# A change to a kernel

A Trainium2 kernel in raw Bass for eight cores. Each change is traced through the code before it is run; then its result is given, and at the end why.

## The reference

~~~python
import jax, jax.numpy as jnp
from jax import lax
import numpy as np
D_MODEL = 1024
BATCH = 8
SEQ = 2048
DEPTH = 2
GRID_W = 64
CTX_LEN = 256
N_HEADS = 8
HEAD_DIM = 64
ATTN_W = N_HEADS * HEAD_DIM
CONV_W = 512
CONV_K = 3
NA_ROWS = 8
NA_COLS = 16
D_FF = 2816
N_EXPERTS = 8
TOP_K = 2
N_DENSE = (DEPTH + 1) // 2
N_MOE = DEPTH // 2
PROJ_W = 3 * ATTN_W + 3 * CONV_W
EPS = 1e-6
NEG_INF = -1e30
kernel_name = "hybrid_natten_shortconv_moe_dit_block"
def rmsnorm(x, g):
    xf = x.astype(jnp.float32)
    y = xf * lax.rsqrt(jnp.mean(xf * xf, axis=-1, keepdims=True) + EPS)
    return y.astype(x.dtype) * g
def modulate(x, g, shift, scale):
    return rmsnorm(x, g) * (1 + scale) + shift
def heads(t):
    return t.reshape(*t.shape[:-1], N_HEADS, HEAD_DIM)
def split_proj(p):
    a, cw = ATTN_W, CONV_W
    q = p[..., :a]
    k = p[..., a:2 * a]
    v = p[..., 2 * a:3 * a]
    bg = p[..., 3 * a:3 * a + cw]
    cg = p[..., 3 * a + cw:3 * a + 2 * cw]
    u = p[..., 3 * a + 2 * cw:]
    return q, k, v, bg, cg, u
def neighbourhood_attention(q, k, v, k_ctx, v_ctx, rpb):
    b, s, h, dh = q.shape
    rows = s // GRID_W
    kh = min(NA_ROWS, rows)
    scale = dh ** -0.5
    q = q.reshape(b, rows, GRID_W, h, dh)
    k = k.reshape(b, rows, GRID_W, h, dh)
    v = v.reshape(b, rows, GRID_W, h, dh)
    r = jnp.arange(rows)
    row_start = jnp.clip(r - kh // 2, 0, rows - kh)
    key_rows = row_start[:, None] + jnp.arange(kh)[None, :]
    k_rows = k[:, key_rows]
    v_rows = v[:, key_rows]
    col = jnp.arange(GRID_W)
    col_start = jnp.clip(col - NA_COLS // 2, 0, GRID_W - NA_COLS)
    in_win = (col[None, :] >= col_start[:, None]) & (col[None, :] < col_start[:, None] + NA_COLS)
    dr = key_rows - r[:, None]
    dc = jnp.clip(col[None, :] - col[:, None], -(NA_COLS - 1), NA_COLS - 1)
    bias = rpb[:, (dr + NA_ROWS - 1)[:, None, :, None], (dc + NA_COLS - 1)[None, :, None, :]]
    s_loc = jnp.einsum('brchd,briwhd->bhrciw', q, k_rows).astype(jnp.float32) * scale + bias[None].astype(jnp.float32)
    s_loc = jnp.where(in_win[:, None, :], s_loc, NEG_INF)
    s_ctx = jnp.einsum('brchd,blhd->bhrcl', q, k_ctx).astype(jnp.float32) * scale
    n_loc = kh * GRID_W
    p = jax.nn.softmax(jnp.concatenate([s_loc.reshape(b, h, rows, GRID_W, n_loc), s_ctx], axis=-1), axis=-1).astype(v.dtype)
    p_loc = p[..., :n_loc].reshape(b, h, rows, GRID_W, kh, GRID_W)
    p_ctx = p[..., n_loc:]
    o = jnp.einsum('bhrciw,briwhd->brchd', p_loc, v_rows) + jnp.einsum('bhrcl,blhd->brchd', p_ctx, v_ctx)
    return o.reshape(b, s, h * dh)
def context_attention(q, k, v):
    b, l, h, dh = q.shape
    s = jnp.einsum('blhd,bmhd->bhlm', q, k).astype(jnp.float32) * (dh ** -0.5)
    p = jax.nn.softmax(s, axis=-1).astype(v.dtype)
    return jnp.einsum('bhlm,bmhd->blhd', p, v).reshape(b, l, h * dh)
def short_conv(u, bg, cg, w_conv):
    s = u.shape[1]
    z = jnp.pad(cg * u, ((0, 0), (CONV_K // 2, CONV_K // 2), (0, 0)))
    y = z[:, 0:s] * w_conv[0]
    for tap in range(1, CONV_K):
        y = y + z[:, tap:tap + s] * w_conv[tap]
    return bg * y
def merge_branches(h, y_attn, y_conv, w_attn_out, w_conv_out, w_gate, b_gate, w_out):
    gates = jax.nn.sigmoid(h @ w_gate + b_gate)
    merged = gates[..., :D_MODEL] * (y_attn @ w_attn_out) + gates[..., D_MODEL:] * (y_conv @ w_conv_out)
    return merged @ w_out
def swiglu(h, wg, wu, wd):
    return (jax.nn.silu(h @ wg) * (h @ wu)) @ wd
def moe_swiglu(h, w_router, w_exp_gate, w_exp_up, w_exp_down):
    logits = (h @ w_router).astype(jnp.float32)
    top_val, top_idx = lax.top_k(logits, TOP_K)
    top_p = jax.nn.softmax(top_val, axis=-1)
    combine = jnp.einsum('...k,...ke->...e', top_p, jax.nn.one_hot(top_idx, N_EXPERTS, dtype=jnp.float32)).astype(h.dtype)
    y = combine[..., 0:1] * swiglu(h, w_exp_gate[0], w_exp_up[0], w_exp_down[0])
    for e in range(1, N_EXPERTS):
        y = y + combine[..., e:e + 1] * swiglu(h, w_exp_gate[e], w_exp_up[e], w_exp_down[e])
    return y
def setup_inputs(seed: int = 0) -> dict:
    key = jax.random.key(seed)
    ks = jax.random.split(key, 26)
    f32 = jnp.float32
    D = D_MODEL
    def nrm(k, shape, scale):
        return jax.random.normal(k, shape, f32) * scale
    return {
        "x": nrm(ks[0], (BATCH, SEQ, D), 1.0),
        "c": nrm(ks[1], (BATCH, D), 1.0),
        "ctx": nrm(ks[2], (BATCH, CTX_LEN, D), 1.0),
        "c_ctx": nrm(ks[3], (D,), 1.0),
        "w_ada": nrm(ks[4], (DEPTH, D, 6 * D), 0.5 * D ** -0.5),
        "b_ada": nrm(ks[5], (DEPTH, 6 * D), 0.02),
        "norm_mix": 1.0 + nrm(ks[6], (DEPTH, D), 0.02),
        "norm_ffn": 1.0 + nrm(ks[7], (DEPTH, D), 0.02),
        "w_in": nrm(ks[8], (DEPTH, D, PROJ_W), D ** -0.5),
        "w_conv": nrm(ks[9], (DEPTH, CONV_K, CONV_W), CONV_K ** -0.5),
        "rpb": nrm(ks[10], (DEPTH, N_HEADS, 2 * NA_ROWS - 1, 2 * NA_COLS - 1), 0.2),
        "w_attn_out": nrm(ks[11], (DEPTH, ATTN_W, D), ATTN_W ** -0.5),
        "w_conv_out": nrm(ks[12], (DEPTH, CONV_W, D), CONV_W ** -0.5),
        "w_gate": nrm(ks[13], (DEPTH, D, 2 * D), D ** -0.5),
        "b_gate": nrm(ks[14], (DEPTH, 2 * D), 0.02),
        "w_out": nrm(ks[15], (DEPTH, D, D), D ** -0.5),
        "w_ffn_gate": nrm(ks[16], (N_DENSE, D, D_FF), D ** -0.5),
        "w_ffn_up": nrm(ks[17], (N_DENSE, D, D_FF), D ** -0.5),
        "w_ffn_down": nrm(ks[18], (N_DENSE, D_FF, D), D_FF ** -0.5),
        "w_router": nrm(ks[19], (N_MOE, D, N_EXPERTS), D ** -0.5),
        "w_exp_gate": nrm(ks[20], (N_MOE, N_EXPERTS, D, D_FF), D ** -0.5),
        "w_exp_up": nrm(ks[21], (N_MOE, N_EXPERTS, D, D_FF), D ** -0.5),
        "w_exp_down": nrm(ks[22], (N_MOE, N_EXPERTS, D_FF, D), D_FF ** -0.5),
        "norm_final": 1.0 + nrm(ks[23], (D,), 0.02),
    }
def reference(x, c, ctx, c_ctx, w_ada, b_ada, norm_mix, norm_ffn, w_in, w_conv, rpb,
              w_attn_out, w_conv_out, w_gate, b_gate, w_out, w_ffn_gate, w_ffn_up, w_ffn_down,
              w_router, w_exp_gate, w_exp_up, w_exp_down, norm_final):
    s_lat = x.shape[1]
    cond_lat = jax.nn.silu(c)
    cond_ctx = jax.nn.silu(c_ctx)
    for l in range(DEPTH):
        last = l == DEPTH - 1
        mod_lat = (cond_lat @ w_ada[l] + b_ada[l])[:, None, :]
        mod_ctx = cond_ctx @ w_ada[l] + b_ada[l]
        sh1, sc1, g1, sh2, sc2, g2 = jnp.split(mod_lat, 6, axis=-1)
        sh1c, sc1c, g1c, sh2c, sc2c, g2c = jnp.split(mod_ctx, 6, axis=-1)
        h = modulate(x, norm_mix[l], sh1, sc1)
        hc = modulate(ctx, norm_mix[l], sh1c, sc1c)
        q, k, v, bg, cg, u = split_proj(h @ w_in[l])
        if last:
            kv_c = hc @ w_in[l][:, ATTN_W:3 * ATTN_W]
            k_c, v_c = kv_c[..., :ATTN_W], kv_c[..., ATTN_W:]
        else:
            q_c, k_c, v_c, bg_c, cg_c, u_c = split_proj(hc @ w_in[l])
        y_attn = neighbourhood_attention(heads(q), heads(k), heads(v), heads(k_c), heads(v_c), rpb[l])
        y_conv = short_conv(u, bg, cg, w_conv[l])
        x = x + g1 * merge_branches(h, y_attn, y_conv, w_attn_out[l], w_conv_out[l], w_gate[l], b_gate[l], w_out[l])
        if not last:
            yc_attn = context_attention(heads(q_c), heads(k_c), heads(v_c))
            yc_conv = short_conv(u_c, bg_c, cg_c, w_conv[l])
            ctx = ctx + g1c * merge_branches(hc, yc_attn, yc_conv, w_attn_out[l], w_conv_out[l], w_gate[l], b_gate[l], w_out[l])
        h = modulate(x, norm_ffn[l], sh2, sc2)
        if not last:
            h = jnp.concatenate([h, modulate(ctx, norm_ffn[l], sh2c, sc2c)], axis=1)
        if l % 2 == 0:
            y = swiglu(h, w_ffn_gate[l // 2], w_ffn_up[l // 2], w_ffn_down[l // 2])
        else:
            y = moe_swiglu(h, w_router[l // 2], w_exp_gate[l // 2], w_exp_up[l // 2], w_exp_down[l // 2])
        x = x + g2 * y[:, :s_lat]
        if not last:
            ctx = ctx + g2c * y[:, s_lat:]
    return rmsnorm(x, norm_final)
~~~

## The kernel

This version passes the check below. Parts that the changes do not touch are left out, as marked.

~~~python
from contextlib import ExitStack
import numpy as np
import concourse.bass as bass
import concourse.mybir as mybir
from concourse.bass_utils import run_bass_kernel_spmd
F32 = mybir.dt.float32
BF16 = mybir.dt.bfloat16
I32 = mybir.dt.int32
AF = mybir.ActivationFunctionType
ALU = mybir.AluOpType
AX = mybir.AxisListType
D = 1024
S_LAT = 2048
L_CTX = 256
T_ALL = S_LAT + L_CTX
# ... lines 16 to 18 left out
TILES = [(0, 512), (512, 512), (1024, 512), (1536, 512), (2048, 256)]
# ... lines 20 to 25 left out
TL_ALL = [0, 1, 2, 3, 4]
class Sig:
    def __init__(self, nc, stack, book, name, step=1):
        self.sem = stack.enter_context(nc.semaphore("s_" + name))
# ... lines 30 to 34 left out
    def tick(self, *key):
        self.n += self.step
        self.new[key] = self.n
        return self.step
# ... lines 39 to 48 left out
    def wait_ge(self, sig, *key):
        v = sig.at(*key)
        if self.seen.get(sig, 0) < v:
            self.e.wait_ge(sig.sem, v)
            self.seen[sig] = v
    def wait_all(self, sig):
        v = sig.total()
        if self.seen.get(sig, 0) < v:
            self.e.wait_ge(sig.sem, v)
            self.seen[sig] = v
# ... lines 59 to 61 left out
ND = 2
# ... lines 63 to 75 left out
        self.lo = 16512
        self.hi = 229344
    def take(self, name, shape, dt, hi=False):
        size = 4 if dt in (F32, I32) else 2
        for d in shape[1:]:
            size *= d
        size = (size + 31) // 32 * 32
        if hi:
            self.hi -= size
            off = self.hi
        else:
            off = self.lo
            self.lo += size
        if self.lo > self.hi:
            raise ValueError(f"sbuf: {name} {self.lo} {self.hi}")
        return self.nc.alloc_sbuf_tensor_at("s_" + name, shape, dt, offset=off)
class Space:
    pass
def v3(t, a):
    return t.rearrange("p (a b) -> p a b", a=a)
# ... lines 96 to 111 left out
def steps(g, n=1):
    for _ in range(n):
        if g is None or next(g, "END") == "END":
            return
def x_ready(e, K, l, n, k, ti):
# ... lines 117 to 123 stand in the diff
    t = pe.e
    def group(bank, n, lhs, rhs, k=8):
        for i in range(k):
            ins = t.matmul(bank[:, :n], lhsT=lhs(i), rhs=rhs(i), start=(i == 0), stop=(i == k - 1))
        return ins
    def norm(l, n, tiles):
        for ti in tiles:
            N = TILES[ti][1]
            for k in range(8):
                if k == 0:
                    pe.wait_ge(K.sd, "free", l, n, ti)
                pe.wait_ge(K.sq, l, n, ti, k)
                t.matmul(K.banks[5][:, :N], lhsT=K.onesb[:], rhs=K.sq_t[k % 2][:, :N], start=(k == 0), stop=(k == 7)).then_inc(
                    K.ss.sem, K.ss.tick(l, n, ti, k))
                yield
            yield
# ... lines 140 to 148 stand in the diff
                ins = t.matmul(K.banks[0][:, o:o + 2], lhsT=slab[:, k, m4 * 128:(m4 + 1) * 128], rhs=K.condS[:, 2 * k:2 * k + 2],
# ... lines 150 to 160 stand in the diff
        for h in range(2):
# ... lines 162 to 168 left out
    def tok_norm(cs):
        for c in cs:
            t0, ti = c * 128, c // 4
# ... lines 172 to 189 left out
    for l in range(2):
        last = l == 1
        tl_q = TL_ALL[:4] if last else TL_ALL
        if last:
# ... lines 194 to 196 left out
                ins = t.matmul(K.banks[0][:, 0:8], lhsT=K.onesf[:], rhs=K.ws_t[:, k * 8:(k + 1) * 8], start=(k == 0), stop=(k == 7))
# ... lines 198 to 205 stand in the diff
        for hp in range(4):
            ring = K.ring_t[l][hp % 2]
            w_q, w_k, w_v = (v3(ring[:, i * 1024:(i + 1) * 1024], 8) for i in range(3))
# ... lines 209 to 211 left out
                pe.wait_ge(K.oev, l, hp - 1, nU - 1)
# ... lines 213 to 225 stand in the diff
                    if g >= 5:
                        pe.wait_ge(*K.proj_freed[(l, hp, g - 5)])
                    if what == "v":
# ... lines 229 to 232 left out
                    else:
                        w = w_q if what == "q" else w_k
                        ins = group(K.banks[b], N, lambda k: w[:, k, :], lambda k: K.hv(k, ti))
                    ins.then_inc(K.proj.sem, K.proj.tick(l, hp, what, ti))
                    K.bank_of[(l, hp, what, ti)] = b
# ... lines 238 to 244 stand in the diff
                    if s >= 2:
                        pe.wait_ge(K.ptc, l, hp, s - 2)
                    for j, (c0, wd, vt) in enumerate(chunks_of(units[s][1])):
                        ins = t.transpose(out=K.ptb[s % 2][0:wd, j * 128:(j + 1) * 128], in_=K.Pb[s % 3][:, c0:c0 + wd], identity=K.identb[:])
# ... lines 249 to 272 left out
                if 0 <= s < nU:
# ... lines 274 to 277 left out
                    for j, (c0, wd, vt) in enumerate(ch):
# ... lines 279 to 288 stand in the diff
            pe.wait_ge(K.ldring[l][j % 2], 4 + j)
            ws = [v3(ring[:, i * 1024:(i + 1) * 1024], 8) for i in range(3)]
            for ti in tl_q:
                N = TILES[ti][1]
                for i, what in enumerate(("b", "c", "u")):
# ... lines 294 to 297 left out
                    ins.then_inc(K.cp.sem, K.cp.tick(l, j, what, ti))
# ... lines 299 to 301 left out
        for hi, hf in enumerate(HALVES[l]):
# ... lines 303 to 313 left out
            for m in range(8):
# ... lines 315 to 319 left out
                for ti in hf:
                    t0, N = TILES[ti]
                    for half in range(2):
# ... lines 323 to 336 left out
                        src = K.yaT[l] if half == 0 else K.ycT[l]
# ... lines 338 to 343 left out
            for gi, (m0, cnt) in enumerate(WO_GROUPS):
# ... lines 345 to 347 left out
                for mm in range(cnt):
                    m2 = m0 + mm
                    for ti in hf:
                        t0, N = TILES[ti]
# ... lines 352 to 370 left out
        for gi, (j0, G) in enumerate(GR):
# ... lines 372 to 376 left out
            for ix in range(6):
                if ix < 5:
                    ti = ix
                    N = TILES[ti][1]
# ... lines 381 to 396 left out
                if ix >= 1:
                    ti = ix - 1
                    N = TILES[ti][1]
                    t0 = TILES[ti][0]
# ... lines 401 to 411 left out
    for _ in tok_norm(range(8, 16)):
# ... lines 413 to 482 left out
def act_program(K, act):
    a = act.e
    hist = []
    def norm(l, n, tiles):
        for ti in tiles:
            t0, N = TILES[ti]
            for k in range(8):
                x_ready(act, K, l, n, k, ti)
                if len(hist) >= 2:
                    act.wait_ge(K.ss, *hist[-2])
                a.activation(out=K.sq_t[k % 2][:, :N], in_=K.xT[:, k, t0:t0 + N], func=AF.Square).then_inc(K.sq.sem, K.sq.tick(l, n, ti, k))
                hist.append((l, n, ti, k))
                yield
            act.wait_ge(K.ss, l, n, ti, 7)
            if K.last_norm:
                K.sd.new[("free", l, n, ti)] = K.sd.n
                act.wait_ge(K.tn, *K.last_norm, 7)
            else:
                K.sd.new[("free", l, n, ti)] = 0
            a.activation(out=K.sd_t[:, :N], in_=K.banks[5][:, :N], func=AF.Ln, bias=K.epst[:], scale=1.0 / D).then_inc(K.sd.sem, K.sd.tick(l, n, ti))
            act.wait_ge(K.sd, l, n, ti)
            a.activation(out=K.rs_t[:, :N], in_=K.sd_t[:, :N], func=AF.Exp, scale=-0.5).then_inc(K.rs.sem, K.rs.tick(l, n, ti))
            K.last_norm = (l, n, ti)
            yield
            if n == 1:
                act.wait_ge(K.mg, 0, 7, ti, 1, "g")
# ... lines 509 to 514 stand in the diff
                    K.h.sem, K.h.tick(l, n, ti, k))
                yield
# ... lines 517 to 541 left out
            a.activation(out=dst[:, h * 512:(h + 1) * 512], in_=K.banks[b0 + h][:, :], func=AF.Copy).then_inc(K.rbev.sem, K.rbev.tick(name, h))
# ... lines 543 to 549 stand in the diff
        if last:
            act.wait_ge(K.cvm)
            act.wait_ge(K.yc, 0, 3)
# ... lines 553 to 565 stand in the diff
                    act.wait_ge(K.proj, l, hp, "q", ti)
                    a.activation(out=K.qT[l][:, t0:t0 + N], in_=K.banks[K.bank_of[(l, hp, "q", ti)]][:, :N], func=AF.Copy, scale=0.125).then_inc(
# ... lines 568 to 570 left out
                a.activation(out=K.Vt[l][:, ti * 4:ti * 4 + n4, :], in_=v3(K.banks[K.bank_of[(l, hp, "v", ti)]][:, :N], n4), func=AF.Copy).then_inc(
                    K.qv.sem, K.qv.tick(l, hp, "v", ti))
            for s in range(-3, nU + 1):
# ... lines 574 to 583 left out
                if 0 <= u < nU:
                    lo = 0 if units[u][1] is not None else 512
# ... lines 586 to 591 left out
        for j in range(4):
            for ti in tl_q:
                t0, N = TILES[ti]
# ... lines 595 to 597 left out
                a.activation(out=K.bgs[l][:, t0:t0 + N], in_=K.banks[K.bank_of[(l, "cv", j, "b", ti)]][:, :N], func=AF.Copy).then_inc(
# ... lines 599 to 606 left out
        for hi, hf in enumerate(HALVES[l]):
# ... lines 608 to 610 left out
            for m in range(8):
                for ti in hf:
                    N = TILES[ti][1]
# ... lines 614 to 633 left out
        for gi, (j0, G) in enumerate(GR):
            for ti in TL_ALL:
                N = TILES[ti][1]
# ... lines 637 to 649 left out
    for _ in tok_norm(range(8, 16)):
# ... lines 651 to 681 left out
    act.wait_all(K.scat)
# ... lines 683 to 695 left out
def dve_program(K, dve):
    v = dve.e
    hist = []
    def norm(l, n, tiles):
        for ti in tiles:
# ... lines 701 to 706 stand in the diff
                if len(hist) >= 2:
                    dve.wait_ge(K.h, *hist[-2])
# ... lines 709 to 726 stand in the diff
                dve.wait_ge(K.rb, name, k - 2)
# ... lines 728 to 730 left out
    def tok_norm(cs):
        for c in cs:
# ... lines 733 to 738 left out
            v.scalar_tensor_tensor(out=K.lg[:, c, :], in0=K.banks[5][:, c * 8:(c + 1) * 8], scalar=rsc, in1=K.cvb_t[:], op0=ALU.mult, op1=ALU.add).then_inc(
# ... lines 740 to 746 left out
            v.tensor_tensor(out=K.htok(c), in0=K.tnw[:, :], in1=K.shbc[:], op=ALU.add).then_inc(K.htk.sem, K.htk.tick(c))
            yield
# ... lines 749 to 766 stand in the diff
            ins.then_inc(K.wp.sem, K.wp.tick())
            K.bank_freed[("abc", 0)] = K.bank_freed[("abc", 1)] = (K.cvb,)
            K.bank_freed[("shbc", 0)] = K.bank_freed[("shbc", 1)] = (K.cvb,)
# ... lines 770 to 777 stand in the diff
            dve.wait_all(K.fd)
# ... lines 779 to 781 left out
        dve.wait_ge(K.ldmask, l)
        for hp in range(4):
            dve.wait_ge(K.ldbias, l, hp)
            if hp > 0:
                dve.wait_ge(K.sc, l, hp - 1, nU - 1)
            for dr in range(15):
                ins = v.tensor_tensor(out=K.biasb[l][:, dr * 64:(dr + 1) * 64], in0=K.biasf[l][:, dr * 64:(dr + 1) * 64], in1=K.maskt[l][:], op=ALU.add)
# ... lines 789 to 794 stand in the diff
                u = s + 2
                if 0 <= u < nU:
                    lo = 0 if units[u][1] is not None else 512
# ... lines 798 to 800 left out
                    v.tensor_reduce(out=K.nmx[u % 3][:], in_=K.S_t[u % 2][:, lo:768], axis=AX.X, op=ALU.max, negate=True).then_inc(K.mx.sem, K.mx.tick(l, hp, u))
# ... lines 802 to 808 left out
                if 0 <= u < nU:
                    lo = 0 if units[u][1] is not None else 512
# ... lines 811 to 813 left out
# ... lines 814 to 821 stand in the diff
                t0, N = TILES[ti]
                dve.wait_ge(K.bc, l, j, "c", ti)
                dve.wait_ge(K.cp, l, j, "u", ti)
                v.tensor_tensor(out=K.zz[l][:, t0:t0 + N], in0=K.t1[ci % 2][:, :N], in1=K.banks[K.bank_of[(l, "cv", j, "u", ti)]][:, :N], op=ALU.mult).then_inc(
                    K.z.sem, K.z.tick(l, j, "u", ti))
                ci += 1
            w0, w1, w2 = (K.vcol(280 + l * 12 + i * 4 + j) for i in range(3))
            dve.wait_ge(K.z, l, j, "u", tl_q[-1])
            ranges = [(0, S_LAT)] if last else [(0, S_LAT), (S_LAT, T_ALL)]
            for (b, e) in ranges:
                z, y = K.zz[l], K.yt[l]
                v.tensor_scalar(out=y[:, b:e], in0=z[:, b:e], scalar1=w1, scalar2=None, op0=ALU.mult).then_inc(K.cvs.sem, K.cvs.tick(l, j, b, 0))
                dve.wait_ge(K.cvs, l, j, b, 0)
                v.scalar_tensor_tensor(out=y[:, b + 1:e], in0=z[:, b:e - 1], scalar=w0, in1=y[:, b + 1:e], op0=ALU.mult, op1=ALU.add).then_inc(
                    K.cvs.sem, K.cvs.tick(l, j, b, 1))
                dve.wait_ge(K.cvs, l, j, b, 1)
                v.scalar_tensor_tensor(out=y[:, b:e - 1], in0=z[:, b + 1:e], scalar=w2, in1=y[:, b:e - 1], op0=ALU.mult, op1=ALU.add).then_inc(
# ... lines 839 to 844 left out
        for hi, hf in enumerate(HALVES[l]):
# ... lines 846 to 851 left out
            for m in range(8):
                for ti in hf:
                    t0, N = TILES[ti]
# ... lines 855 to 860 left out
                    v.tensor_tensor(out=K.mrg[l][:, m, t0 - tb:t0 - tb + N], in0=K.t1[0][:, :N], in1=K.t1[1][:, :N], op=ALU.add).then_inc(K.mr.sem, K.mr.tick(l, m, ti))
                    steps(g5)
            for m2 in range(8):
                for ti in hf:
                    t0, N = TILES[ti]
                    w = 0 if ti < 4 else 1
                    dve.wait_ge(K.wo, l, m2, ti)
                    v.scalar_tensor_tensor(out=K.xT[:, m2, t0:t0 + N], in0=K.banks[K.bank_of[(l, "wo", m2, ti)]][:, :N], scalar=K.modv_t(l, 2, m2, w),
                                           in1=K.xT[:, m2, t0:t0 + N], op0=ALU.mult, op1=ALU.add).then_inc(K.xwo.sem, K.xwo.tick(l, m2, ti))
# ... lines 870 to 877 left out
        def residual(gi, ti):
            t0, N = TILES[ti]
# ... lines 880 to 886 left out
        for gi, (j0, G) in enumerate(GR):
            for ix in range(6):
                if ix < 5:
                    ti = ix
                    t0, N = TILES[ti]
# ... lines 892 to 906 left out
    for _ in tok_norm(range(8, 16)):
# ... lines 908 to 950 left out
    for q in range(4):
        i, c0 = q // 2, (q % 2) * 8
# ... lines 953 to 990 left out
        ins = v.scalar_tensor_tensor(out=wix[:, :, j0:j1], in0=bb.unsqueeze(2).to_broadcast([128, NB, j1 - j0]), scalar=rcv("pio"),
                                     in1=rcv("sio")[:, j0:j1].unsqueeze(1).to_broadcast([128, NB, j1 - j0]), op0=ALU.add, op1=ALU.add)
# ... lines 993 to 998 left out
    def evac(b):
# ... lines 1000 to 1002 left out
        if b >= NY:
            dve.wait_ge(K.scat, b - NY)
# ... lines 1005 to 1023 left out
        v.scalar_tensor_tensor(out=K.obt[c % 8][:], in0=K.xb[c][:], scalar=K.sst[:, 4 + i2:5 + i2], in1=K.shbc[:], op0=ALU.mult, op1=ALU.mult).then_inc(K.ob.sem, K.ob.tick(c))
# ... lines 1025 to 1040 stand in the diff
                pool.wait_ge(K.proj, l, j - 2, "v", 4)
        elif j < 10:
            pool.wait_ge(K.cp, l, j - 6, "u", TL_ALL[-2] if l else 4)
# ... lines 1044 to 1052 left out
        src = j if j < 8 else 8 + (j - 8) % 11
        if src < 16:
            p.dma_start(out=K.ring_t[l][j % 2][:], in_=K.wmix_d[l, src]).then_inc(sig.sem, sig.tick(j))
        else:
            w = 8 * WO_GROUPS[src - 16][1] * 128
            p.dma_start(out=K.ring_t[l][j % 2][:, 0:w], in_=K.wmix_d[l, src][:, 0:w]).then_inc(sig.sem, sig.tick(j))
    def cast(n):
        for i in range(K.ncast, min(K.ncast + n, 2 * NE * NP)):
# ... lines 1061 to 1073 stand in the diff
            ring(l, j)
        if l == 0:
            for m in range(8):
# ... lines 1077 to 1090 stand in the diff
                cast(1)
# ... lines 1092 to 1095 left out
        for job in range(24):
# ... lines 1097 to 1103 left out
            w = 8 * G * 128 if i < 2 else G * 1024
# ... lines 1105 to 1111 stand in the diff
    def rows(b):
        if b >= NHR:
            pool.wait_ge(K.htp, b - NHR)
        p.indirect_dma_start(out=K.hrow[b % NHR][:], out_offset=None, in_=K.hx_d, in_offset=bass.IndirectOffsetOnAxis(ap=K.gidx[:, b:b + 1], axis=0),
                             bounds_check=bnd, oob_is_err=False).then_inc(K.ldh[b % NHR].sem, K.ldh[b % NHR].tick(b))
    def weights(b, i):
# ... lines 1118 to 1122 left out
        sig, prev = K.ldw[loc(i, b)], b - 2 if i < ND else b - 1
        if prev <= 0:
            pool.wait_ge(K.ldw1[loc(i, b)])
        else:
            pool.wait_ge(sig, prev)
        p.indirect_dma_start(out=K.W[loc(i, b)][:], out_offset=None, in_=K.wb_d, in_offset=bass.IndirectOffsetOnAxis(ap=K.widx[:, b * NP + i:b * NP + i + 1], axis=0),
                             bounds_check=bndw, oob_is_err=False).then_inc(sig.sem, sig.tick(b))
    def scatter(b):
        pool.wait_ge(K.eys, b)
        if b > 0:
            pool.wait_ge(K.scat, b - 1)
        else:
            pool.wait_ge(K.rt, "sidx")
        p.indirect_dma_start(out=K.xk_d, out_offset=bass.IndirectOffsetOnAxis(ap=K.sidx[:, b:b + 1], axis=0), in_=K.yst[b % NY][:], in_offset=None,
                             bounds_check=bnd, oob_is_err=True, compute_op=ALU.add).then_inc(K.scat.sem, K.scat.tick(b))
# ... lines 1138 to 1144 left out
    pool.wait_all(K.stz)
# ... lines 1146 to 1157 left out
def first_weights(K, sp, n):
    i = n if n < NP else n - NP
    sp.e.dma_start(out=K.W[n][:], in_=K.wb_d[i * 128:(i + 1) * 128, :]).then_inc(K.ldw1[n].sem, K.ldw1[n].step)
def sp_program(K, sp):
# ... lines 1162 to 1170 stand in the diff
        if l == 1:
# ... lines 1172 to 1179 stand in the diff
                sp.wait_ge(K.bias, l, hp - 1)
            s.dma_start(out=K.biasf[l][:], in_=K.bias_d[l][:, hp * 960:(hp + 1) * 960]).then_inc(K.ldbias.sem, K.ldbias.tick(l, hp))
    def store_h(c):
        sp.wait_ge(K.htk, c)
        s.dma_start(out=K.hx_d[c * 128:(c + 1) * 128, :], in_=K.htok(c)).then_inc(K.ldhx.sem, K.ldhx.tick(c))
    for c in range(16):
        if c == 8:
            sp.wait_all(K.wo)
            sp.wait_all(K.mr)
            sp.wait_all(K.cst)
            for i in range(5):
                first_weights(K, sp, i)
        sp.wait_ge(K.xs, c, 1)
# ... lines 1193 to 1196 left out
    sp.wait_ge(K.xt, 15, 1)
    sp.wait_ge(K.lgm, 15)
    for i in range(5, NP):
        first_weights(K, sp, i)
    sp.wait_ge(K.rt, "end")
    sp.wait_all(K.mapm)
    sp.wait_all(K.ldhx)
    for i in range(NHR - 1):
        sp.wait_ge(K.ldh[i], i)
    for i in range(NP, NP + ND):
        first_weights(K, sp, i)
    sp.wait_all(K.scat)
    for c in range(0, 16, 2):
        s.dma_start(out=K.xb[c][:], in_=K.xk_d[c * 128:(c + 1) * 128, :]).then_inc(K.ldxb[c].sem, K.ldxb[c].tick(c))
    for c in range(16):
        sp.wait_ge(K.ob, c)
        s.dma_start(out=K.out_d[c * 128:(c + 1) * 128, :], in_=K.obt[c % 8][:]).then_inc(K.stout[c % 8].sem, K.stout[c % 8].tick(c))
    for i in range(8):
        sp.wait_all(K.stout[i])
def emit(book):
    nc = bass.Bass("TRN2", target_bir_lowering=False)
    K = Space()
    def din(name, shape):
        return nc.dram_tensor(name, shape, F32, kind="ExternalInput").ap()
    K.xT_d = din("xT", [D, S_LAT])
    K.ctxT_d = din("ctxT", [D, L_CTX])
    K.vecs_d = din("vecs", [128, NV])
    K.ident_d = din("ident", [128, 128])
# ... lines 1225 to 1232 stand in the diff
    K.rc_d = din("rc", [128, NRC])
    K.out_d = nc.dram_tensor("out", [S_LAT, D], F32, kind="ExternalOutput").ap()
    K.wb_d = nc.dram_tensor("wexpb", [NE * NP * 128, 6144], BF16).ap()
    K.hx_d = nc.dram_tensor("htok", [S_LAT, D], BF16).ap()
    K.xk_d = nc.dram_tensor("xtok", [S_LAT + 128, D], F32).ap()
    K.ncast = 0
    K.bank_of, K.proj_freed, K.mg_freed, K.bank_freed, K.zhist, K.mr_hist, K.si_hist, K.last_norm = {}, {}, {}, {}, {}, [], [], None
    with ExitStack() as ctx:
        A = Arena(nc)
        K.xT = A.take("xT", [128, 8, T_ALL], F32, hi=True)
        xoff = A.hi
        K.hT = A.take("hT", [128, 8 * T_ALL], BF16, hi=True)
        hoff = A.hi
        def hv(k, ti):
            t0, N = TILES[ti]
            return K.hT[:, t0 * 8 + k * N:t0 * 8 + (k + 1) * N]
        K.hv = hv
        K.vecs = A.take("vecs", [128, NV], F32)
        K.modsb = A.take("modsb", [128, 192], F32)
        K.amod = A.take("amod", [128, 64], F32)
        K.condS = A.take("condS", [128, 16], BF16)
        K.identf = A.take("identf", [128, 128], F32)
        K.identb = A.take("identb", [128, 128], BF16)
        K.onesb = A.take("onesb", [128, 128], BF16)
        K.onesf = A.take("onesf", [128, 128], F32)
        K.epst = A.take("epst", [128, 1], F32)
        sqoff = A.lo
        K.sqw = A.take("sq", [128, 1024], BF16)
        K.sq_t = [K.sqw[:, i * 512:(i + 1) * 512] for i in range(2)]
        sdrs = A.take("sdrs", [128, 1024], F32)
        K.sd_t, K.rs_t = sdrs[:, 0:512], sdrs[:, 512:1024]
        K.t1w = A.take("t1", [128, 1024], F32)
# ... lines 1265 to 1272 stand in the diff
        K.tnw = A.take("tn", [128, 1024], F32)
        K.tn_t = [K.tnw[:, i * 512:(i + 1) * 512] for i in range(2)]
        ztoff = A.lo
        K.zt = A.take("zt", [128, 256], F32)
        K.xstg = [sdrs, xst1]
        K.mod4 = K.modsb[:].rearrange("p (l i k w) -> p l i k w", l=2, i=6, k=8)
        K.am4 = K.amod[:].rearrange("p (l n k w) -> p l n k w", l=2, n=2, k=8)
# ... lines 1280 to 1285 left out
        K.modv_t, K.av = modv_t, av
        K.vcol = lambda o: K.vecs[:, o:o + 1]
        psbig = ctx.enter_context(nc.psum_tensor("psbig", [128, 3072], F32))
        K.banks = [psbig[:, i * 512:(i + 1) * 512] for i in range(6)]
        K.ptb = [ctx.enter_context(nc.psum_tensor(f"ptb{i}", [128, 1024], BF16)) for i in range(2)]
        K.pxf = [K.ptb[i][:].bitcast(F32) for i in range(2)]
        K.S_t = [psbig[:, i * 1024:i * 1024 + 768] for i in range(2)]
        K.O_t = [psbig[:, 2048 + i * 128:2048 + (i + 1) * 128] for i in range(2)]
        K.accs = [K.banks[4], K.banks[5]]
        K.ring_t, K.yaT, K.qT, K.kT, K.Vt, K.biasf, K.biasb, K.maskt, K.bgs, K.zz, K.yt, K.ycT, K.mrg = ([None, None] for _ in range(13))
# ... lines 1296 to 1351 left out
        K.W = [nc.alloc_sbuf_tensor_at(f"s_w{j}", [128, 6144], BF16, offset=woff[j]) for j in range(NP + ND)]
        K.hrow = [nc.alloc_sbuf_tensor_at(f"s_hr{i}", [128, 1024], BF16, offset=(hrowoff + i * 2048 if i < 2 else x0 + (i - 2) * 2048)) for i in range(NHR)]
# ... lines 1354 to 1356 left out
        K.htok = htok
        K.dg_t = [K.t1w[:, i * 128:(i + 1) * 128] for i in range(2)]
        K.scr = nc.alloc_sbuf_tensor_at("s_scr", [128, 1024], F32, offset=hoff + 32768)
        e8 = lambda x: x.rearrange("p (c e) -> p c e", e=8)
        K.m1, K.m2, K.tt, K.lg2 = [e8(K.scr[:, i * 128:(i + 1) * 128]) for i in range(4)]
        K.ex = [K.scr[:, 512 + i * 16:512 + (i + 1) * 16] for i in range(8)]
        K.em = [K.scr[:, 640 + i * 8:640 + (i + 1) * 8] for i in range(8)]
        K.cmpt = K.scr[:, 768:768 + 128]
        K.mb = K.scr[:, 896:904]
        K.mA = [nc.alloc_sbuf_tensor_at(f"s_ma{i}", [128, 1024], F32, offset=hoff + i * 4096)[:] for i in range(2)]
        K.mR = [nc.alloc_sbuf_tensor_at(f"s_mr{i}", [128, 8, NV3], F32, offset=hoff + 8192 + i * 3744)[:] for i in range(2)]
        K.mG = nc.alloc_sbuf_tensor_at("s_mg", [128, 8, NB + 1], F32, offset=hoff + 8192 + 7488)[:]
        K.Ab, K.Sx, K.Tb = K.sqw[:, 0:128], K.sqw[:, 128:256], K.sqw[:, 256:264]
        K.yst = [sdrs, K.t1w] + [nc.alloc_sbuf_tensor_at(f"s_ys{i}", [128, 1024], F32, offset=hoff + 28672 + i * 4096) for i in range(2)]
        K.hbT = [nc.alloc_sbuf_tensor_at(f"s_hb{i}", [128, 1024], BF16, offset=tnoff + i * 2048) for i in range(2)]
        K.esil = [nc.alloc_sbuf_tensor_at(f"s_sl{i}", [128, 256], F32, offset=r1off + i * 1024) for i in range(3)]
        K.eact = [nc.alloc_sbuf_tensor_at(f"s_ab{i}", [128, 256], BF16, offset=r1off + 3072 + i * 512 if i < 2 else sqoff) for i in range(3)]
        K.eacT = [nc.alloc_sbuf_tensor_at(f"s_at{i}", [128, 256], BF16, offset=sqoff + 512 + i * 512) for i in range(3)]
        K.etb = [K.ptb[0], K.banks[3].bitcast(BF16)]
        K.xb = [nc.alloc_sbuf_tensor_at(f"s_xb{i}", [128, 1024], F32, offset=xoff + i * 4096) for i in range(16)]
        K.obt = [nc.alloc_sbuf_tensor_at(f"s_ob{i}", [128, 1024], F32, offset=base + i * 4096) for i in range(8)]
        def sig(name, step=1):
            return Sig(nc, ctx, book, name, step)
        K.const, K.cond, K.mod0, K.mod1, K.modw, K.modv = (sig(n) for n in ("const", "cond", "mod0", "mod1", "modw", "modv"))
        K.sq, K.ss, K.sd, K.rs, K.tn, K.h = (sig(n) for n in ("sq", "ss", "sd", "rs", "tn", "h"))
        K.proj, K.qv, K.kk, K.bias, K.sc, K.mx, K.exd, K.ri, K.pn, K.tp, K.ptc, K.ov, K.oev, K.pz = (
            sig(n) for n in ("proj", "qv", "kk", "bias", "sc", "mx", "exd", "ri", "pn", "tp", "ptc", "ov", "oev", "pz"))
# ... lines 1384 to 1386 left out
        K.wp, K.cvm, K.cvb, K.dg, K.rb, K.rbev, K.xt, K.xs, K.st, K.lgm, K.lgt, K.tkn, K.htk = (
            sig(n) for n in ("wp", "cvm", "cvb", "dg", "rb", "rbev", "xt", "xs", "st", "lgm", "lgt", "tkn", "htk"))
        K.rt, K.rk, K.e4, K.eg, K.esl, K.eab, K.ed, K.eys, K.ob = (
# ... lines 1390 to 1398 stand in the diff
        K.ldw = [sig(f"ldw{j}", 16) for j in range(NP + ND)]
        K.ldw1 = [sig(f"ldwf{j}", 16) for j in range(16)]
# ... lines 1401 to 1420 left out
def _prep_shared(inp):
    f = lambda a: np.ascontiguousarray(np.asarray(a, np.float32))
    sh = {}
# ... lines 1424 to 1434 left out
    g = g.reshape(2, 4, 2, 15, 64, 64)
    g = g.transpose(0, 2, 4, 1, 3, 5)
    sh["biasT"] = np.ascontiguousarray(g.reshape(2, 128, 4 * 15 * 64))
# ... lines 1438 to 1447 stand in the diff
# ... lines 1448 to 1462 left out
    def slab(w, k):
# ... lines 1464 to 1516 left out
def make_in_maps(inp):
    sh = _prep_shared(inp)
# ... lines 1519 to 1534 left out
~~~

## The check

Each version is built for the chip and then run in the instruction-level simulator with its race detector on. The run must end, and the outputs must be finite and agree with the reference within bounds. A version can fail by a data race, a semaphore race, a deadlock, NaN or inf, wrong values, a read of memory that it has not written, or a refusal by the build. The simulator fills memory that was never written with NaN and refuses most reads of bytes that still belong to an earlier tile.

## Change 1, to the kernel above

~~~diff
--- before.py
+++ after.py
@@ -117,7 +117,7 @@
     if n == 1:
         e.wait_ge(K.xwo, l, k, ti)
     elif l == 0:
-        e.wait_all(K.ldx)
+        e.wait_all(K.ldx[ti])
     else:
         e.wait_ge(K.xff, len(GR) - 1, k, ti)
 def pe_program(K, pe):
@@ -140,9 +140,9 @@
             for k in range(8):
                 yield
     pe.wait_ge(K.cond)
-    for cb in range(12):
-        pe.wait_ge(K.ldada[cb % 3], cb)
-        slab = v3(K.ada_t[cb % 3][:], 8)
+    for cb in range(4):
+        pe.wait_ge(K.ldada[cb], cb)
+        slab = v3(K.ada_t[cb][:], 8)
         for m4 in range(4):
             o = (cb * 4 + m4) * 2
             for k in range(8):
@@ -150,11 +150,12 @@
                                start=(k == 0), stop=(k == 7))
         ins.then_inc(K.mod0.sem, K.mod0.tick(cb))
     def mod1():
-        for m in range(48):
+        for m in range(80):
             pe.wait_ge(K.ldada1[m % 8], m)
             slab = v3(K.ada1_t[m % 8][:], 8)
             for k in range(8):
-                ins = t.matmul(K.banks[5][:, 2 * m:2 * m + 2], lhsT=slab[:, k, :], rhs=K.condS[:, 2 * k:2 * k + 2], start=(k == 0), stop=(k == 7))
+                o = 96 + 2 * m if m < 32 else 2 * (m - 32)
+                ins = t.matmul(K.banks[5][:, o:o + 2], lhsT=slab[:, k, :], rhs=K.condS[:, 2 * k:2 * k + 2], start=(k == 0), stop=(k == 7))
             ins.then_inc(K.mod1.sem, K.mod1.tick(m))
             yield
     def row_bcast(name, b0):
@@ -198,8 +199,8 @@
             ins.then_inc(K.cvm.sem, K.cvm.tick())
             row_bcast("abc", 1)
             row_bcast("shbc", 3)
-        for _ in norm(l, 0, TL_ALL):
-            pass
+        gn = norm(l, 0, TL_ALL)
+        steps(gn, 17)
         units = units_of(l)
         nU = len(units)
         g1 = mod1() if l == 0 else None
@@ -213,13 +214,15 @@
             elif last:
                 pe.wait_ge(K.rbev, "shbc", 1)
             else:
-                pe.wait_ge(K.modv, 0)
+                pe.wait_ge(K.modv, 0, "a")
             g = 0
             for ti in TL_ALL:
                 N = TILES[ti][1]
                 for k in range(8):
                     pe.wait_ge(K.h, l, 0, ti, k)
-                for what in ("q", "k", "v"):
+                for wi, what in enumerate(("q", "k", "v")):
+                    if hp == 0:
+                        steps(gn, (3, 3, 11)[wi])
                     if what == "q" and ti not in tl_q:
                         continue
                     b = g % 5
@@ -238,7 +241,7 @@
                     K.proj_freed[(l, hp, g)] = (K.qv, l, hp, what, ti) if what != "k" else (K.kk, l, hp, ti)
                     g += 1
             for s in range(-3, nU + 1):
-                if s % 3 == 0:
+                if s % 2 == 0:
                     steps(g1)
                 if 0 <= s < nU:
                     pe.wait_ge(K.pn, l, hp, s)
@@ -279,10 +282,10 @@
                         ins = t.matmul(K.O_t[s % 2], lhsT=K.Vt[l][0:wd, vt, :], rhs=K.PTs[s % 2][0:wd, j * 128:(j + 1) * 128],
                                        start=(j == 0), stop=(j == len(ch) - 1), skip_group_check=True)
                     ins.then_inc(K.ov.sem, K.ov.tick(l, hp, s))
-        steps(g1, 48)
+        steps(g1, 80)
         pe.wait_ge(K.oev, l, 3, nU - 1)
         if l == 0:
-            pe.wait_ge(K.modv, 1)
+            pe.wait_ge(K.modv, 1, "a")
         g = 0
         for j in range(4):
             ring = K.ring_t[l][j % 2]
@@ -509,6 +512,7 @@
             elif l == 1:
                 act.wait_ge(K.fg, NJ - 1, ti, "u")
             w = 0 if ti < 4 else 1
+            act.wait_ge(K.modv, *((0, "a") if (l, n) == (0, 0) else (1, "a")))
             for k in range(8):
                 act.wait_ge(K.tn, l, n, ti, k)
                 a.activation(out=K.hv(k, ti), in_=K.tn_t[k % 2][:, :N], func=AF.Identity, scale=K.av(l, n, k, w), bias=K.modv_t(l, 3 * n, k, w)).then_inc(
@@ -543,7 +547,6 @@
     act.wait_ge(K.ldvec)
     a.activation(out=K.condS[:], in_=K.vecs[:, 0:16], func=AF.Silu).then_inc(K.cond.sem, K.cond.tick())
     act.wait_ge(K.const, 2)
-    act.wait_ge(K.modv, 0)
     for l in range(2):
         last = l == 1
         tl_q = TL_ALL[:4] if last else TL_ALL
@@ -553,13 +556,15 @@
             a.activation(out=K.cvb_t[:], in_=K.banks[0][:, 0:8], func=AF.Copy).then_inc(K.cvb.sem, K.cvb.tick())
             row_bcast("abc", K.abc, 1)
             row_bcast("shbc", K.shbc, 3)
-        for _ in norm(l, 0, TL_ALL):
-            pass
+        gn = norm(l, 0, TL_ALL)
+        steps(gn, 17)
         units = units_of(l)
         nU = len(units)
         for hp in range(4):
             for ti in TL_ALL:
                 t0, N = TILES[ti]
+                if hp == 0:
+                    steps(gn, 17)
                 if hp > 0:
                     act.wait_ge(K.ov, l, hp - 1, nU - 1)
                 if ti in tl_q:
@@ -701,6 +706,9 @@
             t0, N = TILES[ti]
             for k in range(9):
                 yield
+            if (l, n, ti) == (0, 0, 0):
+                dve.wait_ge(K.mod0, 3)
+                mod_finish(0, "a", K.banks[0][:, 0:32], 0, 32, (0,))
             for k in range(8):
                 x_ready(dve, K, l, n, k, ti)
                 dve.wait_ge(K.rs, l, n, ti)
@@ -709,18 +717,15 @@
                 v.tensor_tensor(out=K.tn_t[k % 2][:, :N], in0=K.xT[:, k, t0:t0 + N], in1=K.rs_t[:, :N], op=ALU.mult).then_inc(K.tn.sem, K.tn.tick(l, n, ti, k))
                 hist.append((l, n, ti, k))
                 yield
-    def mod_finish(l, bank):
-        v.tensor_tensor(out=K.modsb[:, l * 96:(l + 1) * 96], in0=bank[:, 0:96], in1=K.vecs[:, 16 + l * 96:16 + (l + 1) * 96], op=ALU.add).then_inc(
-            K.modw.sem, K.modw.tick(l))
-        dve.wait_ge(K.modw, l)
-        for n in range(2):
+    def mod_finish(l, part, src, c0, c1, norms):
+        v.tensor_tensor(out=K.modsb[:, l * 96 + c0:l * 96 + c1], in0=src, in1=K.vecs[:, 16 + l * 96 + c0:16 + l * 96 + c1], op=ALU.add).then_inc(
+            K.modw.sem, K.modw.tick(l, part))
+        dve.wait_ge(K.modw, l, part)
+        for n in norms:
             no = (208 if n == 0 else 224) + l * 8
             for w in range(2):
                 ins = v.scalar_tensor_tensor(out=K.am4[:, l, n, :, w], in0=K.mod4[:, l, 1 + 3 * n, :, w], scalar=1.0, in1=K.vecs[:, no:no + 8], op0=ALU.add, op1=ALU.mult)
-                if (n, w) != (1, 1):
-                    ins.then_inc(K.modw.sem, K.modw.tick(l, n, w))
-                else:
-                    ins.then_inc(K.modv.sem, K.modv.tick(l))
+        ins.then_inc(K.modv.sem, K.modv.tick(l, part))
     def row_bcast(name, col):
         for k in range(8):
             if k >= 2:
@@ -749,18 +754,15 @@
     v.memset(K.onesb[:], 1.0).then_inc(K.const.sem, K.const.tick(0))
     v.memset(K.onesf[:], 1.0).then_inc(K.const.sem, K.const.tick(1))
     v.memset(K.epst[:], 1e-6).then_inc(K.const.sem, K.const.tick(2))
+    v.memset(K.zt[:], 0.0).then_inc(K.const.sem, K.const.tick(3))
     dve.wait_ge(K.ldvec)
-    dve.wait_ge(K.mod0, 11)
-    v.memset(K.zt[:], 0.0).then_inc(K.const.sem, K.const.tick(3))
-    mod_finish(0, K.banks[0])
-    dve.wait_ge(K.modv, 0)
     for l in range(2):
         last = l == 1
         tl_q = TL_ALL[:4] if last else TL_ALL
         if last:
             dve.wait_all(K.ldwr)
             dve.wait_all(K.stz)
-            dve.wait_ge(K.modv, 1)
+            dve.wait_ge(K.modv, 1, "a")
             for k in range(8):
                 v.tensor_scalar(out=K.wp_t[:, k * 8:(k + 1) * 8], in0=K.wr_t[:, k * 8:(k + 1) * 8], scalar1=K.av(1, 1, k, 0), scalar2=None, op0=ALU.mult)
                 ins = v.tensor_scalar(out=K.ws_t[:, k * 8:(k + 1) * 8], in0=K.wr_t[:, k * 8:(k + 1) * 8], scalar1=K.modv_t(1, 3, k, 0), scalar2=None, op0=ALU.mult)
@@ -770,8 +772,8 @@
             dve.wait_ge(K.ldidf)
             row_bcast("abc", lambda k: K.av(1, 1, k, 0))
             row_bcast("shbc", lambda k: K.modv_t(1, 3, k, 0))
-        for _ in norm(l, 0, TL_ALL):
-            pass
+        gn = norm(l, 0, TL_ALL)
+        steps(gn, 17)
         units = units_of(l)
         nU = len(units)
         if last:
@@ -789,6 +791,8 @@
             ins.then_inc(K.bias.sem, K.bias.tick(l, hp))
             for ti in TL_ALL:
                 t0, N = TILES[ti]
+                if hp == 0:
+                    steps(gn, 17)
                 dve.wait_ge(K.proj, l, hp, "k", ti)
                 v.tensor_copy(out=K.kT[l][:, t0:t0 + N], in_=K.banks[K.bank_of[(l, hp, "k", ti)]][:, :N]).then_inc(K.kk.sem, K.kk.tick(l, hp, ti))
             for s in range(-3, nU + 1):
@@ -814,8 +818,10 @@
                     v.tensor_scalar(out=K.Pb[u % 3][:, 64 + lo:832], in0=K.Pb[u % 3][:, 64 + lo:832], scalar1=K.rinv[u % 3][:], scalar2=None, op0=ALU.mult).then_inc(
                         K.pn.sem, K.pn.tick(l, hp, u))
         if l == 0:
-            dve.wait_ge(K.mod1, 47)
-            mod_finish(1, K.banks[5])
+            dve.wait_ge(K.mod1, 79)
+            mod_finish(0, "b", K.banks[5][:, 96:160], 32, 96, (1,))
+            mod_finish(1, "a", K.banks[5][:, 0:96], 0, 96, (0, 1))
+            dve.wait_ge(K.modv, 1, "a")
         ci = 0
         for j in range(4):
             for ti in tl_q:
@@ -1025,16 +1031,12 @@
 def pool_program(K, pool):
     p = pool.e
     p.dma_start(out=K.identb[:], in_=K.ident_d).then_inc(K.ldidb.sem, K.ldidb.tick())
-    for cb in range(12):
-        if cb >= 3:
-            pool.wait_ge(K.mod0, cb - 3)
-        p.dma_start(out=K.ada_t[cb % 3][:], in_=K.wada_d[0, cb]).then_inc(K.ldada[cb % 3].sem, K.ldada[cb % 3].tick(cb))
+    for cb in range(4):
+        p.dma_start(out=K.ada_t[cb][:], in_=K.wada_d[cb]).then_inc(K.ldada[cb].sem, K.ldada[cb].tick(cb))
     def ring(l, j):
         sig = K.ldring[l][j % 2]
         if j in (0, 1):
-            if l == 0:
-                pool.wait_ge(K.modv, 0)
-            else:
+            if l == 1:
                 pool.wait_all(K.fd)
         elif j <= 5:
             if j - 2 < 4:
@@ -1061,13 +1063,11 @@
             p.dma_start(out=K.wb_d[i * 64:(i + 1) * 64, :], in_=K.wexp_d[i * 64:(i + 1) * 64, :]).then_inc(K.cst.sem, K.cst.tick(i))
             K.ncast = i + 1
     def slab1(m):
-        if m >= 48:
+        if m >= 80:
             return
         sig = K.ldada1[m % 8]
         if m >= 8:
             pool.wait_ge(K.mod1, m - 8)
-        else:
-            pool.wait_ge(K.modv, 0)
         p.dma_start(out=K.ada1_t[m % 8][:], in_=K.wada1_d[m]).then_inc(sig.sem, sig.tick(m))
     for l in range(2):
         for j in range(2):
@@ -1077,14 +1077,14 @@
                 slab1(m)
             for hp in range(4):
                 ring(0, hp + 2)
-                for m in range(12):
-                    slab1(12 * hp + 8 + m)
-                    if m % 3:
+                for m in range(20):
+                    slab1(20 * hp + 8 + m)
+                    if m % 2:
                         cast(1)
         else:
             for j in range(2, 6):
                 ring(l, j)
-                cast(11)
+                cast(14)
         for j in range(6, 30):
             ring(l, j)
             if l == 1 or j < 27:
@@ -1105,7 +1105,7 @@
             sig = K.ldff[job % 6]
             p.dma_start(out=K.ff_t[job % 6][:, 0:w], in_=K.wffn_d[gi, i][:, 0:w]).then_inc(sig.sem, sig.tick(job))
             if job >= 8:
-                cast(4 if job < 20 else 2)
+                cast(2)
         p.dma_start(out=K.ust_t[:], in_=K.rc_d[:, NRCS:NRC]).then_inc(K.ldust.sem, K.ldust.tick())
     bnd = p.to_reg(S_LAT + 127)
     bndw = p.to_reg(NE * NP * 128 - 1)
@@ -1162,9 +1162,10 @@
     s = sp.e
     s.dma_start(out=K.vecs[:], in_=K.vecs_d).then_inc(K.ldvec.sem, K.ldvec.tick())
     s.dma_start(out=K.identf[:], in_=K.ident_d).then_inc(K.ldidf.sem, K.ldidf.tick())
-    for k in range(8):
-        s.dma_start(out=K.xT[:, k, 0:S_LAT], in_=K.xT_d[k * 128:(k + 1) * 128, :]).then_inc(K.ldx.sem, K.ldx.tick(k, 0))
-        s.dma_start(out=K.xT[:, k, S_LAT:T_ALL], in_=K.ctxT_d[k * 128:(k + 1) * 128, :]).then_inc(K.ldx.sem, K.ldx.tick(k, 1))
+    for ti, (t0, N) in enumerate(TILES):
+        for k in range(8):
+            src = K.xT_d[k * 128:(k + 1) * 128, t0:t0 + N] if ti < 4 else K.ctxT_d[k * 128:(k + 1) * 128, :]
+            s.dma_start(out=K.xT[:, k, t0:t0 + N], in_=src).then_inc(K.ldx[ti].sem, K.ldx[ti].tick(k))
     sp.wait_ge(K.const, 3)
     s.dma_start(out=K.xk_d[S_LAT:S_LAT + 128, :].rearrange("p (a b) -> p a b", a=4), in_=K.zt[:].unsqueeze(1).to_broadcast([128, 4, 256])).then_inc(K.stz.sem, K.stz.tick())
     for l in range(2):
@@ -1172,8 +1173,6 @@
             sp.wait_all(K.fd)
             s.dma_start(out=K.wr_t[:], in_=K.wr_d).then_inc(K.ldwr.sem, K.ldwr.tick())
             s.dma_start(out=K.rc_t[:], in_=K.rc_d[:, 0:NRCS]).then_inc(K.ldrc.sem, K.ldrc.tick())
-        else:
-            sp.wait_ge(K.modv, 0)
         s.dma_start(out=K.maskt[l][:], in_=K.mask_d[:, 0:64]).then_inc(K.ldmask.sem, K.ldmask.tick(l))
         for hp in range(4):
             if hp > 0:
@@ -1225,8 +1224,8 @@
     K.mask_d = din("mask", [128, 15 * 64])
     K.bias_d = din("biasT", [2, 128, 4 * 15 * 64])
     K.wr_d = din("wr", [128, 64])
-    K.wada_d = din("wada", [2, 12, 128, 4096])
-    K.wada1_d = din("wadaL1", [48, 128, 1024])
+    K.wada_d = din("wada", [4, 128, 4096])
+    K.wada1_d = din("wadaL1", [80, 128, 1024])
     K.wmix_d = din("wmix", [2, 19, 128, 3072])
     K.wffn_d = din("wffn", [8, 3, 128, 3072])
     K.wexp_d = din("wexp", [NE * NP * 128, 6144])
@@ -1265,8 +1264,7 @@
         K.t1 = [K.t1w[:, i * 512:(i + 1) * 512] for i in range(2)]
         K.lg = A.take("lg", [128, 16, 8], F32)
         lo0 = A.lo
-        K.ada_t = [A.take(f"wada{i}", [128, 4096], BF16) for i in range(3)]
-        A.lo = lo0
+        K.ada_t = [nc.alloc_sbuf_tensor_at(f"s_wada{i}", [128, 4096], BF16, offset=hoff + i * 8192) for i in range(4)]
         r1off = A.lo
         xst1 = A.take("xst1", [128, 1024], F32)
         tnoff = A.lo
@@ -1390,9 +1388,10 @@
             sig(n) for n in ("rt", "rk", "e4", "eg", "esl", "eab", "ed", "eys", "ob"))
         K.rmap, K.mapm, K.htp, K.hbc, K.etp, K.ecp = (sig(n) for n in ("rmap", "mapm", "htp", "hbc", "etp", "ecp"))
         K.cst, K.ldhx = (sig(n, 16) for n in ("cst", "ldhx"))
-        K.ldvec, K.ldidf, K.ldidb, K.ldx, K.stz, K.ldwr, K.ldrc, K.ldust, K.ldmask, K.ldbias, K.scat = (
-            sig(n, 16) for n in ("ldvec", "ldidf", "ldidb", "ldx", "stz", "ldwr", "ldrc", "ldust", "ldmask", "ldbias", "scat"))
-        K.ldada = [sig(f"ldada{i}", 16) for i in range(3)]
+        K.ldvec, K.ldidf, K.ldidb, K.stz, K.ldwr, K.ldrc, K.ldust, K.ldmask, K.ldbias, K.scat = (
+            sig(n, 16) for n in ("ldvec", "ldidf", "ldidb", "stz", "ldwr", "ldrc", "ldust", "ldmask", "ldbias", "scat"))
+        K.ldada = [sig(f"ldada{i}", 16) for i in range(4)]
+        K.ldx = [sig(f"ldx{i}", 16) for i in range(5)]
         K.ldada1 = [sig(f"ldadb{i}", 16) for i in range(8)]
         K.ldring = [[sig(f"ldring{l}{i}", 16) for i in range(2)] for l in range(2)]
         K.ldff = [sig(f"ldff{i}", 16) for i in range(6)]
@@ -1438,10 +1437,10 @@
     wr = f(inp["w_router"])[0]
     sh["wr"] = np.ascontiguousarray(wr.reshape(8, 128, 8).transpose(1, 0, 2).reshape(128, 64))
     wa = f(inp["w_ada"])
-    wa = wa.reshape(2, 8, 128, 12, 512).transpose(0, 3, 2, 1, 4)
-    sh["wada"] = np.ascontiguousarray(wa.reshape(2, 12, 128, 4096))
-    wa1 = f(inp["w_ada"])[1].reshape(8, 128, 48, 128).transpose(2, 1, 0, 3)
-    sh["wadaL1"] = np.ascontiguousarray(wa1.reshape(48, 128, 1024))
+    w0 = wa[0].reshape(8, 128, 12, 512).transpose(2, 1, 0, 3)
+    sh["wada"] = np.ascontiguousarray(w0[:4].reshape(4, 128, 4096))
+    w1 = np.concatenate([wa[0][:, 2048:], wa[1]], axis=1).reshape(8, 128, 80, 128).transpose(2, 1, 0, 3)
+    sh["wadaL1"] = np.ascontiguousarray(w1.reshape(80, 128, 1024))
     rc = np.zeros((128, NRC), np.float32)
     def put(n, v):
         o, w = RC[n]
~~~

### Trace

1. Inventory, in diff order.
 - `x_ready`: waits on `K.ldx[ti]`, one load semaphore per token tile.
 - PE mod0: 4 slabs instead of 12, bank 0 columns 0:32.
 - `mod1`: 80 slabs into bank 5.
 - PE/ACT/DVE: `norm(l, 0)` becomes `gn`, stepped inside the hp 0 projection.
 - `mod_finish`: three parts, keys (0,"a"), (0,"b"), (1,"a").
 - DVE head: `zt` memset earlier, mod0 work moved into the norm.
 - Pool: `modv` waits dropped from `ring` and `slab1`; slab count and cast pacing changed.
 - SP: x loads per tile; wait on `modv` dropped.
 - `K.ada_t`: moved to `hoff`, 4 × 8192 bytes.
 - Host: `wada` [4,128,4096], `wadaL1` [80,128,1024].

2. Loads. Each `ldx[ti]` receives 8 DMAs of +16, and `wait_all` asks for 128. The Trainium skill warns that intermediate counts on a semaphore shared by DMAs in flight prove nothing; here only the full total is used.

3. Host layout. `w0` has axes (cb, p, k, 512), and its first 4 slabs are columns 0:2048, that is shift1 and scale1. `w1` joins 4096 and 6144 columns: 10240 = 80 × 128. For m = 0, column 2048 is chunk 16, so modsb column 32; the source is bank 5 column 96. m = 31 goes to 158:160, m = 32 to 0:2, m = 79 to 94:96. `mod_finish(0, "b", ...[:, 96:160], 32, 96, (1,))` matches, 64 columns each. Norm 1 reads index 4, columns 64:80, which are in part b. Part a covers indices 0 and 1, enough for norm 0.

4. Does `ada_t` collide with hT? It covers 32768 of 36864 bytes. The last mod0 matmul ticks `mod0(3)`, DVE waits on it, then ticks `modv(0,"a")`, and ACT waits on that before any `hv` write. Closed. The scratch that ada formerly occupied is now free at the start, which is why the waits in `ring` and before `zt` went. The offsets of rings, masks and `ada1_t` are left out and cannot be added up here.

5. `mod_finish` increments `modv` only on the last scalar_tensor_tensor. The Trainium skill gives VectorE a strict FIFO queue. The three increments count 1, 2, 3, so waiting for (1,"a") covers (0,"b"). DVE itself waits on `modw` before reading modsb and on (1,"a") before the conv and merge. ACT at (0,1) waits on (1,"a").

6. Stepping. PE norm yields 8 + 1 + 8 = 17 per tile, ACT 8 + 1 + 8, DVE 9 + 8. Before hp 0, tile 0 is emitted. During ti = 0, PE emits ss 0..2 of tile 1, q, ss 3..5, k, ss 6..7, v. ACT emits all of norm tile 1 before evacuating q of tile 0; its squares need only those ss. PE's q/k/v of tile 0 use banks 0..2 with no freed wait, so no cycle. At ti = 1, g = 5 waits for q of tile 0, which ACT emits before norm tile 2. DVE emits tn of tile 1, then kk of tile 0, then tn of tile 2, consistent. At ti = 4 the generator is exhausted. In layer 1 the steps precede the `continue` for tile 4's q, so the count holds.

7. Bank 5: does `mod1` overwrite sums that ACT still reads? PE waits for `h(l,0,4,k)` before tile 4's projection, which follows ACT's Ln of bank 5. S_t uses banks 0..3 and O_t bank 4. Bank 0 is protected from q by `pe.wait_ge(K.modv, 0, "a")`. In layer 1, `rbev` "shbc" 1 precedes the projections.

8. Slab queue. hp 0 issues slabs 8..27, waiting up to mod1 19. The last projection `v` of hp p gates ring p + 2. Ring 3 follows slab 27 and is used at hp 3, by when earlier attention has stepped mod1 further; nU's definition is left out, but passing 19 within hp 0..2 needs only 20 even steps over three loops. Rings 4 and 5 are consumed after `steps(g1, 80)`. Slabs 68..79 follow ring 5, whose wait is on hp 3's projection. No cycle appears.

9. Cast pacing. `cast` runs to `min(K.ncast + n, 2 * NE * NP)`, each call writing 64 rows of `wb_d`. One expert holds 3 × 1024 × 2816 weights; a piece holds 128 × 6144, so NP = 11 and 176 casts are needed.
 - Before: layer 0, m % 3 gives 8 × 4 = 32; j 6..26 gives 21; jobs 8..19 give 48 and 20..23 give 8; layer 1, 11 × 4 = 44, and j 6..29 gives 24. Sum 177, enough by one.
 - After: m % 2 gives 10 × 4 = 40; 21; 16 jobs × 2 = 32; 14 × 4 = 56; 24. Sum 173.
 Three casts, i = 173..175, are not issued by printed lines.

10. Does another line cast the rest? Lines 1092 to 1095 and 1097 to 1103 are left out, and whether one casts the remainder cannot be read. The new sum would be exactly 176 if the `j < 27` limit were forgotten. On the printed lines, rows 11072..11263 of `wb_d` stay unwritten: half of piece 86 and piece 87, both of expert 7 (77..87). `sp.wait_all(K.cst)` waits only for casts that were issued, so there is no hang. The gather `in_=K.wb_d` for expert 7 then reads them.

11. Weighing. Norm interleave, banks, modulation parts and hT overlay close. The one fault on the printed lines is the cast shortfall of three, certain on every schedule unless a left-out line finishes the casting. It would show as a gather of never-written DRAM, with NaN following. The forecast is an unwritten read, with real doubt from the hidden lines.

Verdict before the run: it reads memory that it has not written, or goes out of bounds (chance of passing: 42 in 100).

### Result

The version produced NaN or inf.

~~~text
NonfiniteError: wexpb has 393216 nan elements, 50% of the runs that the gather moves
~~~

## Trying a fix

Steps 9 and 10 found it: 173 of 176 casts are issued. A gather moves 128 × 6144 elements; 393216 is 64 × 6144, the uncast half of piece 86. Three more casts are needed; `cast(14)`, run four times, can supply them without touching the new slab pacing.

~~~diff
--- before.py
+++ after.py
@@ -1085,5 +1085,5 @@
             for j in range(2, 6):
                 ring(l, j)
-                cast(14)
+                cast(15)
         for j in range(6, 30):
             ring(l, j)
~~~

The sum becomes 40 + 21 + 32 + 60 + 24 = 177, and the `min` in `cast` stops it at 176, so every row of `wb_d` is written. `wait_all(K.cst)` takes the larger total before the weights are read. No semaphore or buffer is added. The remaining risk is a fault behind the NaN, in the moved overlays or the interleaved norm, but the failing run had already reached the expert gathers. Chance of passing: 90 in 100.

The patched version passed the check.

The passing run confirms that four more steps, of which the `min` lets three issue a cast, are enough, and that no fault the check can see lay behind the NaN. The patch cures the shortfall and keeps the smaller first modulation load, the interleaved norm and the slab pacing. It only adds four portions between the layer 1 ring loads. Raising `cast(2)` in the job loop could have supplied them too. The patched version was not run on a chip.

## Why change 1 failed

Every row that the gather can move must have been written; that rule comes from the message and the code. `sp.wait_all(K.cst)` does not enforce it, since it waits only for DMAs that were issued.

Before the change nothing but the count protected these lines. With the job loop run once, the passing kernel asked for 177 steps against 176 needed, a margin of one, and the `min` stopped it at 176. By the code a chip would be harmed too (not run), since expert 7 would use whatever bytes the DRAM held.

The trace in hindsight. The forecast of an unwritten read was right. Steps 9 and 10 decided it, and their count and their half-written piece hold. One clause of step 9 is inexact: a call `cast(n)` writes up to n × 64 rows, not 64, though its sums rightly count steps of 64 rows. Step 9 also took the job loop as run once. Step 10 left open whether a hidden line finishes the casting, and the result settles that none did. Step 8 leaned on an unprinted `nU`; the patched version, which keeps the slab loop, shows no deadlock there.

To carry over. When a change re-paces work that is issued in capped portions along other loops, add up every portion against the total needed, because a wait for all issued DMAs does not notice the ones never issued.
